# A change to a kernel

A Trainium2 kernel in raw Bass for eight cores. Each change is traced through the code before it is run; then its result is given, and at the end why.

## The inputs

From the reference program:

~~~python
D_MODEL = 2048
BATCH = 1
SEQ = 512
DEPTH = 1
GRID_W = 64
CTX_LEN = 256
EPS = 1e-6
NEG_INF = -1e30
NA_HEADS = 16
NA_HEAD_DIM = 64
NA_WIDTH = NA_HEADS * NA_HEAD_DIM
NA_WIN_H = 8
NA_WIN_W = 16
NA_QBLOCK_W = 16
NA_BAND_W = NA_QBLOCK_W + NA_WIN_W
NA_SCALE = NA_HEAD_DIM ** -0.5
MLA_HEADS = 8
MLA_NOPE_DIM = 128
MLA_ROPE_DIM = 64
MLA_V_DIM = 128
MLA_WIDTH = MLA_HEADS * MLA_V_DIM
MLA_Q_RANK = 768
MLA_KV_RANK = 512
MLA_Q_BLOCK = 128
MLA_SCALE = (MLA_NOPE_DIM + MLA_ROPE_DIM) ** -0.5
ROPE_THETA = 10000.0
PEER_HEADS = 8
PEER_N_KEYS = 128
PEER_N_EXPERTS = PEER_N_KEYS * PEER_N_KEYS
PEER_KEY_DIM = 256
PEER_TOPK = 16
PEER_TOKEN_BLOCK = 128
IN_SPLITS = (NA_WIDTH, NA_WIDTH, NA_WIDTH, MLA_Q_RANK, MLA_KV_RANK, MLA_ROPE_DIM, D_MODEL, D_MODEL)
IN_COLS = sum(IN_SPLITS)
kernel_name = 'hybrid_natten_mla_peer_dit_block'
_drawn_inputs = setup_inputs
def setup_inputs(seed: int = 0) -> dict:
    key = jax.random.key(seed)
    ks = jax.random.split(key, 24)
    f32 = jnp.float32
    L = DEPTH
    def nrm(k, shape, scale):
        return jax.random.normal(k, shape, f32) * scale
    def gain(k, shape):
        return 1.0 + 0.1 * jax.random.normal(k, shape, f32)
    return {
        'x': nrm(ks[0], (BATCH, SEQ, D_MODEL), 1.0),
        'c': nrm(ks[1], (BATCH, D_MODEL), 1.0),
        'ctx': nrm(ks[2], (BATCH, CTX_LEN, D_MODEL), 1.0),
        'c_ctx': nrm(ks[3], (D_MODEL,), 1.0),
        'w_ada': nrm(ks[4], (L, D_MODEL, 6 * D_MODEL), 0.5 * D_MODEL ** -0.5),
        'b_ada': nrm(ks[5], (L, 6 * D_MODEL), 0.01),
        'g_pre_mix': gain(ks[6], (L, D_MODEL)),
        'g_post_mix': gain(ks[7], (L, D_MODEL)),
        'g_pre_ffn': gain(ks[8], (L, D_MODEL)),
        'g_post_ffn': gain(ks[9], (L, D_MODEL)),
        'w_in': nrm(ks[10], (L, D_MODEL, IN_COLS), D_MODEL ** -0.5),
        'na_rpb': nrm(ks[11], (L, NA_HEADS, 2 * NA_WIN_H - 1, 2 * NA_WIN_W - 1), 0.1),
        'mla_g_q': gain(ks[12], (L, MLA_Q_RANK)),
        'mla_w_q_b': nrm(ks[13], (L, MLA_Q_RANK, MLA_HEADS * (MLA_NOPE_DIM + MLA_ROPE_DIM)), MLA_Q_RANK ** -0.5),
        'mla_g_kv': gain(ks[14], (L, MLA_KV_RANK)),
        'mla_w_kv_b': nrm(ks[15], (L, MLA_KV_RANK, MLA_HEADS * (MLA_NOPE_DIM + MLA_V_DIM)), MLA_KV_RANK ** -0.5),
        'w_branch_a': nrm(ks[16], (L, NA_WIDTH, D_MODEL), NA_WIDTH ** -0.5),
        'w_branch_b': nrm(ks[17], (L, MLA_WIDTH, D_MODEL), MLA_WIDTH ** -0.5),
        'w_out': nrm(ks[18], (L, D_MODEL, D_MODEL), D_MODEL ** -0.5),
        'peer_w_query': nrm(ks[19], (L, D_MODEL, PEER_HEADS * PEER_KEY_DIM), D_MODEL ** -0.5),
        'peer_subkeys': nrm(ks[20], (L, PEER_HEADS, 2, PEER_N_KEYS, PEER_KEY_DIM // 2), (PEER_KEY_DIM // 2) ** -0.5),
        'peer_u': nrm(ks[21], (L, PEER_N_EXPERTS, D_MODEL), D_MODEL ** -0.5),
        'peer_v': nrm(ks[22], (L, PEER_N_EXPERTS, D_MODEL), (PEER_HEADS * PEER_TOPK) ** -0.5),
    }
def setup_inputs(seed=0):
    import zlib
    import numpy as np
    out = dict(_drawn_inputs(seed))
    spreads = {}
    factors = {}
    for name, (base, spread) in spreads.items():
        noise = np.random.default_rng([zlib.crc32(name.encode()), seed]).standard_normal(out[name].shape)
        drawn = base * np.exp(spread * noise) if base else spread * noise
        out[name] = jnp.asarray(drawn.astype(out[name].dtype))
    for name, factor in factors.items():
        out[name] = (out[name] * factor).astype(out[name].dtype)
    return out
~~~

## The kernel

This version passes the check below. Parts that the changes do not touch are left out, as marked.

~~~python
import numpy as np
import concourse.bass as bass
from concourse import mybir
F32 = mybir.dt.float32
F32R = mybir.dt.float32r
U32 = mybir.dt.uint32
ALU = mybir.AluOpType
ACT = mybir.ActivationFunctionType
AX = mybir.AxisListType
NCORES = 8
P = 128
D = 2048
KD = D // P
OWN = 64
ROWS, GRID_W = 8, 64
COLS = GRID_W // NCORES
BAND = 24 * ROWS
CTX = 256
NKV = BAND + CTX
T = 512
TC = T + CTX
NCH = TC // P
EPS = 1e-6
MLA_SCALE = float((128 + 64) ** -0.5)
NA_SCALE = 0.125
RANK = 512
NRC = RANK // P
QRANK = 768
PAIRS = 8
MPAIRS = 4
NEXP = 16384
# ... lines 32 to 35 left out
RING = 16384
W_SEMS = 12
MOD_GROUPS = 4
FILL = [("ada2", u) for u in range(ADA2)] + [("gt2_dve", u) for u in range(GT2_DVE)]
SIZE = {"ada1": 2048, "ckv": 1024, "kpe": 1024, "ka": 2048, "va": 2048, "qa": 2048, "cq": 1536, "gate": 2048,
# ... lines 41 to 44 left out
    def take(name, *ids):
        units.extend((name, i) for i in ids)
    def filler(n):
        units.extend(next(fill) for _ in range(n))
# ... lines 49 to 108 left out
NA_GATES = dict(zip((0, 2, 3, 4, 5, 6, 7, 8), range(8, 24, 2)))
ML_UNITS = [("gate", 24), ("gate", 26), ("gate", 28), ("gate", 30), ("wa", 0), ("wa", 2)]
UNITS = unit_order()
AT = {u: n for n, u in enumerate(UNITS)}
PE_UNITS = [u for u in UNITS if u not in FILL]
PE_AT = {u: n for n, u in enumerate(PE_UNITS)}
def ring_places():
    at, places, pe_free, fill_free = 0, [], [], []
    for n, (name, _) in enumerate(UNITS):
        size = SIZE[name]
        if at + size > RING:
            at = 0
        under = [UNITS[m] for m in range(n) if places[m] < at + size and at < places[m] + SIZE[UNITS[m][0]]]
        under += UNITS[max(n - W_SEMS, 0):max(n - W_SEMS + 1, 0)]
        pe_free.append(max([PE_AT[u] + 1 for u in under if u in PE_AT], default=0))
        fill_free.append(max([FILL.index(u) + 1 for u in under if u not in PE_AT], default=0))
        places.append(at)
        at += size
    return places, pe_free, fill_free
PLACE, PE_FREE, FILL_FREE = ring_places()
FILL_BY_GROUP = (0, 0, 3, 3)
FILL_CKV = 10
FILL_KPE = 3
FILL_KPT = 10
FILL_CQ = 18
N_VEC = 58
VEC_B, VEC_PRE, VEC_GQ, VEC_GKV = 0, 32, 48, 54
U_SLOTS = V_SLOTS = 7
GT2_AT = 8
BATCH = 2
BC_SLOTS = 2
K_BANKS = (7, 0)
GATE_BANKS = (7, 4, 7, 4)
ABS_BANKS = (0, 6, 3, 5)
BRANCH_BANKS = ((4, 1), (0, 7))
def build(nc, a):
    m = {}
    def region(at, *spec):
        for name, shape, dt in spec:
            n = (4 * int(np.prod(shape[1:])) + 31) // 32 * 32
            m[name] = nc.alloc_sbuf_tensor_at(name, shape, dt, offset=at)
            at += n
        assert at <= nc.sbuf_usable_end, (spec[0][0], at, nc.sbuf_usable_end)
        return at
    fixed = region(16512,
                   ("ident", [P, P], F32), ("ones", [P, P], F32), ("halves", [P, P], F32),
                   ("iota", [P, 16], F32), ("vecs", [P, N_VEC], F32), ("cvec", [P, 2 * KD], F32), ("csig", [P, 2 * KD], F32),
                   ("csilu", [P, 2 * KD + 32], F32), ("c1", [P, KD], F32), ("mod1", [P, 32, 2], F32), ("scale1", [P, KD, 2], F32),
                   ("eps", [P, 1], F32), ("ckv_ss", [P, 8], F32), ("ckv_root", [P, 8], F32), ("ckv_rs", [P, 8], F32),
                   ("ss", [P, 8], F32), ("root", [P, 8], F32), ("rs", [P, 8], F32),
                   ("nmax", [P, 16], F32), ("nraw", [P, 4], F32), ("rsum", [P, 16], F32), ("rinv", [P, 16], F32),
                   ("own_rope", [P, 2, 32], F32), ("swap", [P, P], F32),
# ... lines 161 to 179 left out
    region(kv_at, ("q_abs", [P, MPAIRS, NRC, P], F32), ("ml_p", [P, 2, TC], F32), ("ml_pT", [P, 2, NCH, P], F32),
           ("olat", [P, 2, NRC, P], F32))
    row_at = region(vec_at, ("g1", [P, 2, 512], F32), ("scale2", [P, 2, 512], F32), ("gate2", [P, 2, 512], F32),
                    ("xo", [P, 2, 512], F32), ("shift2", [P, 2, 512], F32))
    sel_at = region(row_at, ("gt2_rows", [P, 512], F32))
# ... lines 185 to 203 left out
    N_EARLY = 4
# ... lines 205 to 209 left out
    M = type("M", (), m)
    ps = nc.alloc_psum_tensor("ps", [P, 8, 512], F32)
# ... lines 212 to 218 left out
    (c_ld, const_ld, kt_ld, acc_zero, acc_ld, fill_used, na_ld, c_stage_ld, subk_ld, out_st) = (sem(n) for n in (
        "c_loaded", "consts_loaded", "key_tables_loaded", "sums_cleared", "sums_seeded", "filler_added",
        "na_inputs_loaded", "late_inputs_loaded", "subkeys_loaded", "out_stored"))
# ... lines 222 to 234 left out
    (bm_ok, na_s, na_add, na_max, na_exp, na_rinv, na_p, na_t, na_pT, na_pv, na_o, abs_mm, abs_ok, ml_s, ml_raw, ml_max, ml_exp,
     ml_rinv, ml_p, ml_t, ml_pT, ml_pv, ml_olat, ob_ok) = (sem(n) for n in (
# ... lines 237 to 239 left out
         "ml_latent_copied", "ml_out"))
    (y_part, y_ok, y_t, yT_ok, z_sq, zn_ok, x1_ok, x1_sq, h2_ok, h2n_ok, h2_hi_ok, h2_lo_ok, h2_t, h2T_ok, gt2_rows_ok, gt2_mm, gate2_ok) = (
        sem(n) for n in ("branches_gated", "y_ready", "y_transposed", "yT_ready", "z_squares", "z_normed", "x1_ready",
                         "x1_squares", "h2_ready", "h2_normed", "h2_hi_ready", "h2_lo_ready", "h2_transposed", "h2T_ready", "gate2_rows", "gate2_spread", "gate2_ready"))
    (q_ok, pq_t, qT_ok, sc_mm, sc_ok, tk, te_ok, tex_ok, sel_ok, sel_t, idx_ok, gateT_ok, wz_zero, ident_r_ok, bc, dot_ok,
     dsum_ok, gelu_ok, wz_ok, pv_ok, f_sq, f_n, out_ok) = (sem(n) for n in (
         "query_copied", "query_transposed", "queryT_ready", "key_scores", "key_scores_copied", "topk_step", "top_scores_ready",
         "top_exp_ready", "choice_ready", "choice_transposed", "expert_rows_ready", "expert_gates_ready", "weights_cleared",
         "ident_r_ready", "h2_rows_spread", "dots_ready", "dots_added", "gelu_ready", "weights_ready", "rows_added", "ffn_squares",
         "ffn_normed", "out_ready"))
    def done(unit, i):
        return PE_AT[unit, i] + 1
    half = lambda h: slice(OWN * h, OWN * h + OWN)
    def parts(k):
        return (M.x_kv[:, k, 0:BAND], 0), (M.x_kv[:, k, BAND:NKV], 1), (M.x_rest[:, k, :], 0)
    with nc.Block() as block:
        @block.sync
        def _(sp):
            sp.dma_start(M.cvec[:, :], a["cvec"]).then_inc(c_ld, 16)
            for g in range(MOD_GROUPS):
                ks = slice(4 * g, 4 * g + 4)
                sp.dma_start(M.x_kv[:, ks, :], a["x_kvT"][:, ks, :]).then_inc(x_ld[g], 16)
                sp.dma_start(M.x_rest[:, ks, :], a["x_restT"][:, ks, :]).then_inc(x_ld[g], 16)
            for n, (name, i) in enumerate(UNITS):
                if PE_FREE[n]:
                    sp.wait_ge(unit_done, PE_FREE[n])
                if FILL_FREE[n]:
                    sp.wait_ge(fill_used, FILL_FREE[n])
                sp.dma_start(M.w[:, PLACE[n]:PLACE[n] + SIZE[name]], a[name][i]).then_inc(w_ld[n % W_SEMS], 16)
                if (name, i) == ("wa", 0):
                    sp.wait_ge(na_pv, PAIRS)
                    for t in ("g1", "scale2", "gate2", "xo"):
                        sp.dma_start(m[t][:, :, :], a[t]).then_inc(c_stage_ld, 16)
                    sp.dma_start(M.gt2_rows[:, :], a["b_gt2"]).then_inc(c_stage_ld, 16)
                if (name, i) == ("wa", 7):
                    sp.wait_ge(ml_pv, MPAIRS)
                    sp.dma_start(M.subk[:, :, :], a["subk"]).then_inc(subk_ld, 16)
            sp.wait_ge(out_ok, 1)
            sp.dma_start(a["out"], M.out[:, :, :]).then_inc(out_st, 16)
            sp.wait_ge(out_st, 16)
        @block.gpsimd
        def _(pool):
            pool.memset(M.acc[:, :, :], 0.0).then_inc(acc_zero, 1)
            pool.wait_ge(acc_zero, 1)
            pool.memset(M.kpe[:, :], 0.0).then_inc(kpe_zero, 1)
            pool.dma_start(M.acc[0:1, 0:3, :].rearrange("p s n -> p (s n)"), a["b_ada2"]).then_inc(acc_ld, 16)
            def gather(t, slots, ld, src):
                pool.indirect_dma_start(slots[t % len(slots)][:, :], None, a[src],
                                        bass.IndirectOffsetOnAxis(ap=M.idx[:, t:t + 1], axis=0)
                                        ).then_inc(ld[t % len(slots)], 16)
            pool.wait_ge(idx_ok, 1)
            for t in range(OWN + 2):
                if t == N_EARLY:
                    pool.wait_ge(unit_done, done("gt2", GT2_UNITS - 1))
                if t < OWN:
                    if t >= U_SLOTS:
                        pool.wait_ge(dot_ok, 2 * (t - U_SLOTS) + 2)
                    gather(t, u_slot, u_ld, "peer_u")
                if t >= 2:
                    if t - 2 >= V_SLOTS:
                        pool.wait_ge(pv_ok, t - 2 - V_SLOTS + 1)
                    gather(t - 2, v_slot, v_ld, "peer_v")
        @block.scalar
        def _(act):
            for name in ("ones", "ident", "vecs", "halves", "iota", "own_rope", "swap"):
                act.dma_start(m[name][:], a[name]).then_inc(const_ld, 16)
            for name in ("key_cos", "key_sin"):
# ... lines 307 to 309 left out
            for k in range(KD):
                if k % 4 == 0:
                    act.wait_ge(x_ld[k // 4], 32)
                if k >= 2:
                    act.wait_ge(sq_sum, k)
                act.activation(M.sq[:, k % 2, 0:NKV], M.x_kv[:, k, :], ACT.Square)
                act.activation(M.sq[:, k % 2, NKV:TC], M.x_rest[:, k, :], ACT.Square).then_inc(sq_ok, 1)
            act.wait_ge(ss_ok, 1)
            act.wait_ge(eps_ok, 1)
            act.activation(M.xroot[:, :], psf[:, 1024:1024 + TC], ACT.Sqrt, bias=M.eps[:, 0:1], scale=1.0 / D).then_inc(xroot_ok, 1)
            for g in range(MOD_GROUPS):
                act.wait_ge(unit_done, done("ada1", 8 * g + 7))
# ... lines 322 to 332 left out
            for c in range(NCH):
                act.activation(M.ckv_tok[:, c, :], ps[:, c, :], ACT.Square, accum_out=M.ckv_ss[:, c:c + 1]).then_inc(ckv_sq, 1)
            act.wait_ge(ckv_sq, NCH)
            act.activation(M.ckv_root[:, 0:NCH], M.ckv_ss[:, 0:NCH], ACT.Sqrt, bias=M.eps[:, 0:1], scale=1.0 / RANK
# ... lines 337 to 340 left out
            def k_copy(b):
                act.wait_ge(unit_done, done("ka", b))
                act.activation(M.kT[:, b, :], ps[:, K_BANKS[b % 2], 0:NKV], ACT.Copy).then_inc(k_ok, 1)
            def ckvT_copy(r):
                act.wait_ge(ckv_t, r + 1)
                b = 1 + 2 * (r % 2)
                act.activation(M.ckvT[:, r, :], psf[:, 512 * b:512 * b + TC], ACT.Copy,
                               scale=M.vecs[:, VEC_GKV + r:VEC_GKV + r + 1]).then_inc(ckvT_ok, 1)
# ... lines 349 to 360 left out
            def v_copy(g):
                act.wait_ge(unit_done, done("va", 4 * g + 3))
                act.activation(M.val[:, :, 512 * g:512 * g + 512], ps[:, 1:4, :], ACT.Copy)
                act.activation(M.val_end[:, g, :], ps[:, 4, 0:256], ACT.Copy).then_inc(v_ok, 1)
# ... lines 365 to 374 left out
            act.wait_ge(unit_done, done("cq", 7))
            act.activation(M.cqn[:, :], ps[:, 6, 0:384], ACT.Square, accum_out=M.ss[:, 0:1]).then_inc(cq_sq, 1)
            act.wait_ge(ssum_mm, 1)
            act.activation(M.root[:, 0:1], ps[:, 5, 0:1], ACT.Sqrt, bias=M.eps[:, 0:1], scale=1.0 / QRANK).then_inc(root_ok, 1)
            act.wait_ge(rs_ok, 1)
            act.activation(M.cqn[:, :], ps[:, 6, 0:384], ACT.Copy, scale=M.rs[:, 0:1]).then_inc(cqn_ok, 1)
            act.wait_ge(cq_t, 1)
            for c in range(6):
# ... lines 383 to 388 left out
            def gate_copy(b):
                act.wait_ge(unit_done, done("gate", 8 * b + 7))
                act.activation(M.sg[:, b // 2, b % 2, :], ps[:, GATE_BANKS[b], :], ACT.Copy).then_inc(gate_ok, 1)
# ... lines 392 to 396 left out
            def na_exp_(s):
                act.wait_ge(na_max, s + 1)
                act.activation(M.na_p[:, s % 2, :], ps[:, 6 * (s % 2), 0:NKV], ACT.Exp, bias=M.nmax[:, s:s + 1],
                               accum_out=M.rsum[:, s:s + 1]).then_inc(na_exp, 1)
            def na_pT_(s):
                act.wait_ge(na_t, s + 1)
                b = 3 + 2 * (s % 2)
                act.activation(M.na_pT[:, s % 2, 0:3, :], ps[:, b, 0:384].rearrange("p (c n) -> p c n", n=P), ACT.Copy)
                act.activation(M.na_pT[half(s % 4 // 2), s % 2, 3, :], ps[half(s % 4 // 2), b, 384:512], ACT.Copy).then_inc(na_pT, 1)
# ... lines 406 to 423 left out
            for s in range(MPAIRS + 3):
                if s == 4:
                    gate_copy(3)
                if s < MPAIRS:
# ... lines 428 to 430 left out
                    act.activation(M.ml_p[:, s % 2, :], psf[:, 1024 * (s % 2) + 64:1024 * (s % 2) + 64 + TC], ACT.Exp,
                                   bias=M.nmax[:, 8 + s:9 + s], scale=MLA_SCALE, accum_out=M.rsum[:, 8 + s:9 + s]).then_inc(ml_exp, 1)
                if 1 <= s <= MPAIRS:
                    act.wait_ge(ml_t, s)
# ... lines 435 to 444 left out
            act.wait_ge(unit_done, done("wo", 15))
            act.activation(M.zn[:, :, :], ps[:, 2:4, :], ACT.Square, accum_out=M.ss[:, 1:2]).then_inc(z_sq, 1)
            act.wait_ge(ssum_mm, 2)
            act.activation(M.root[:, 1:2], ps[:, 0, 0:1], ACT.Sqrt, bias=M.eps[:, 0:1], scale=1.0 / D).then_inc(root_ok, 1)
            act.wait_ge(x1_ok, 1)
            act.activation(M.h2[:, :, :], M.x1[:, :, :], ACT.Square, accum_out=M.ss[:, 2:3]).then_inc(x1_sq, 1)
            act.wait_ge(ssum_mm, 3)
            act.activation(M.root[:, 2:3], ps[:, 1, 0:1], ACT.Sqrt, bias=M.eps[:, 0:1], scale=1.0 / D).then_inc(root_ok, 1)
            for j in range(2):
                act.wait_ge(h2_t, j + 1)
                for h in range(2):
                    last = act.activation(M.h2T[:, 8 * j + 4 * h:8 * j + 4 * h + 4, :],
                                          ps[:, 4 + j, :].rearrange("p (c h t) -> p h c t", h=2, t=OWN)[:, h], ACT.Copy)
                last.then_inc(h2T_ok, 1)
            act.activation(M.h2_hi[:, :, :], M.h2[:, :, :], ACT.Copy).then_inc(h2_hi_ok, 1)
            act.activation(M.ident_r[:, :], M.ident[:, :], ACT.Copy).then_inc(ident_r_ok, 1)
            for j in range(2):
                act.wait_ge(unit_done, done("wq", 8 * j + 7))
                act.activation(M.q_sb[:, j, :], ps[:, 6 + j, :], ACT.Copy).then_inc(q_ok, 1)
                act.wait_ge(pq_t, j + 1)
                act.activation(M.qT[:, 4 * j:4 * j + 4, :], ps[:, 2 + j, :].rearrange("p (c n) -> p c n", n=P), ACT.Copy
                               ).then_inc(qT_ok, 1)
                act.wait_ge(sc_mm, j + 1)
                act.activation(M.sc[:, 4 * j:4 * j + 4, :], ps[:, j, :].rearrange("p (c n) -> p c n", n=P), ACT.Copy
                               ).then_inc(sc_ok, 1)
            act.wait_ge(te_ok, 2)
            act.activation(M.tex[:, :, :], M.te[:, :, :], ACT.Exp).then_inc(tex_ok, 1)
            for b in range(OWN // BATCH):
                act.wait_ge(dsum_ok, b + 1)
                ts = slice(BATCH * b, BATCH * b + BATCH)
                act.activation(M.eact[:, ts], M.dsum[:, ts], ACT.Gelu).then_inc(gelu_ok, 1)
            act.wait_ge(pv_ok, OWN)
            act.activation(M.zn[:, :, :], ps[:, 0:2, :], ACT.Square, accum_out=M.ss[:, 3:4]).then_inc(f_sq, 1)
            act.wait_ge(ssum_mm, 4)
            act.activation(M.root[:, 3:4], ps[:, 2, 0:1], ACT.Sqrt, bias=M.eps[:, 0:1], scale=1.0 / D).then_inc(root_ok, 1)
        @block.vector
        def _(dve):
            dve.memset(M.eps[:, :], EPS).then_inc(eps_ok, 1)
            dve.memset(M.csilu[:, 2 * KD:], 0.0).then_inc(csilu_ok, 1)
            dve.wait_ge(csig_ok, 1)
            dve.tensor_tensor(M.csilu[:, 0:2 * KD], M.cvec[:, :], M.csig[:, :], ALU.mult).then_inc(csilu_ok, 1)
            dve.wait_ge(csilu_ok, 2)
            dve.tensor_copy(M.c1[:, :], M.csilu[:, 0:2 * KD].rearrange("p (k c) -> p k c", c=2)[:, :, 0]).then_inc(csilu_ok, 1)
            dve.memset(M.xsum[:, :], 0.0).then_inc(sq_sum, 1)
            for k in range(KD):
                dve.wait_ge(sq_ok, k + 1)
                dve.wait_ge(sq_sum, k + 1)
                dve.tensor_tensor(M.xsum[:, :], M.xsum[:, :], M.sq[:, k % 2, :], ALU.add).then_inc(sq_sum, 1)
            dve.wait_ge(xroot_ok, 1)
            dve.reciprocal(M.xrs[:, :], M.xroot[:, :]).then_inc(xrs_ok, 1)
            dve.wait_ge(xrs_ok, 1)
            taken = [0]
            def fill(n):
                for u in range(taken[0], taken[0] + n):
                    at, (k, section) = AT[FILL[u]], (u % KD, u // KD)
                    dve.wait_ge(w_ld[at % W_SEMS], 16 * (at // W_SEMS + 1))
                    if u:
                        dve.wait_ge(fill_used, u)
                    dve.scalar_tensor_tensor(M.acc[:, section, :], M.w[:, PLACE[at]:PLACE[at] + D], M.c1[:, k:k + 1],
                                             M.acc[:, section, :], ALU.mult, ALU.add).then_inc(fill_used, 1)
                taken[0] += n
            def x_normed(k0, k1):
                for k in range(k0, k1):
                    dve.tensor_tensor(M.x_kv[:, k, :], M.x_kv[:, k, :], M.xrs[:, 0:NKV], ALU.mult)
                    dve.tensor_tensor(M.x_rest[:, k, :], M.x_rest[:, k, :], M.xrs[:, NKV:TC], ALU.mult).then_inc(xn_ok, 1)
            dve.wait_ge(const_ld, 16 * 7)
            dve.wait_ge(csilu_ok, 3)
            dve.wait_ge(acc_ld, 16)
            x_normed(0, 12)
            for g in range(MOD_GROUPS):
                ks = slice(4 * g, 4 * g + 4)
                if g == 1:
                    x_normed(12, KD)
# ... lines 518 to 520 left out
                for t in range(2):
                    kt = slice(KD * t + 4 * g, KD * t + 4 * g + 4)
                    dve.tensor_tensor(M.mod1[:, kt, :].rearrange("p (j n) c -> p j n c", n=2),
                                      ps[:, 6, 0:256].rearrange("p (n t j r) -> p t j n r", n=2, t=2, j=2)[:, t, :, :, 0:2],
                                      M.vecs[:, VEC_B + KD * t + 4 * g:VEC_B + KD * t + 4 * g + 4].rearrange("p (j n) -> p j n", n=2)
                                      .unsqueeze(3).to_broadcast([P, 2, 2, 2]), ALU.add).then_inc(mod1_ok, 1)
                dve.wait_ge(mod1_ok, 2 * g + 2)
                dve.scalar_tensor_tensor(M.scale1[:, ks, :], M.mod1[:, KD + 4 * g:KD + 4 * g + 4, :], 1.0,
                                         M.vecs[:, VEC_PRE + 4 * g:VEC_PRE + 4 * g + 4].unsqueeze(2).to_broadcast([P, 4, 2]),
                                         ALU.add, ALU.mult).then_inc(scale1_ok, 1)
                dve.wait_ge(scale1_ok, g + 1)
                for k in (4 * g, 4 * g + 2):
# ... lines 533 to 543 left out
            def rope(out, src, tmp, cos, sin, mul, mul_n, ok):
                x1, x2 = src[:, :, 0:32], src[:, :, 32:64]
                dve.tensor_tensor(tmp[0], x2, sin, ALU.mult)
                dve.tensor_tensor(tmp[1], x1, sin, ALU.mult)
                dve.tensor_tensor(out[:, :, 0:32], x1, cos, ALU.mult)
                dve.tensor_tensor(out[:, :, 32:64], x2, cos, ALU.mult).then_inc(mul, 1)
                dve.wait_ge(mul, mul_n)
                dve.tensor_tensor(out[:, :, 0:32], out[:, :, 0:32], tmp[0], ALU.subtract)
                dve.tensor_tensor(out[:, :, 32:64], out[:, :, 32:64], tmp[1], ALU.add).then_inc(ok, 1)
            dve.wait_ge(unit_done, done("kpe", 0))
            dve.wait_ge(kpe_zero, 1)
# ... lines 555 to 561 left out
            dve.wait_ge(kp_t, 1)
            dve.tensor_tensor(M.kpe_s[:, :], ps[:, 6, 0:NKV], M.key_sin[:, :], ALU.mult).then_inc(kp_mul, 1)
            dve.wait_ge(kp_mul, 1)
            dve.tensor_tensor(M.kpT[:, :], M.kpT[:, :], M.kpe_s[:, :], ALU.add).then_inc(kpT_ok, 1)
            dve.wait_ge(na_ld, 32)
            dve.tensor_tensor(M.bias[:, :, :], M.bias[:, :, :], M.mask[:, :].unsqueeze(1).to_broadcast([P, PAIRS, BAND]),
                              ALU.add).then_inc(bm_ok, 1)
            fill(FILL_CQ)
            dve.wait_ge(root_ok, 1)
            dve.reciprocal(M.rs[:, 0:1], M.root[:, 0:1]).then_inc(rs_ok, 1)
            fill(ADA2 + GT2_EARLY - taken[0])
            dve.wait_ge(unit_done, done("qb", 5))
# ... lines 574 to 577 left out
            def softmax_norm(p, exp, n, col, rinv, probs):
                dve.wait_ge(exp, n)
                dve.reciprocal(M.rinv[:, col:col + 1], M.rsum[:, col:col + 1]).then_inc(rinv, 1)
                dve.wait_ge(rinv, n)
                dve.tensor_scalar(p, p, M.rinv[:, col:col + 1], None, ALU.mult).then_inc(probs, 1)
            dve.wait_ge(bm_ok, 1)
            for s in range(PAIRS + 2):
                if s < PAIRS:
                    b = 6 * (s % 2)
                    dve.wait_ge(na_s, s + 1)
                    dve.tensor_tensor(ps[:, b, 0:BAND], ps[:, b, 0:BAND], M.bias[:, s, :], ALU.add).then_inc(na_add, 1)
                    dve.wait_ge(na_add, s + 1)
                    dve.tensor_reduce(M.nmax[:, s:s + 1], ps[:, b, 0:NKV], AX.X, ALU.max, negate=True).then_inc(na_max, 1)
# ... lines 591 to 596 left out
            for s in range(MPAIRS + 3):
                if s < MPAIRS:
# ... lines 599 to 601 left out
                    dve.wait_ge(ml_raw, s + 1)
                    dve.tensor_scalar(M.nmax[:, 8 + s:9 + s], M.nraw[:, s:s + 1], MLA_SCALE, None, ALU.mult).then_inc(ml_max, 1)
                    softmax_norm(M.ml_p[:, s % 2, :], ml_exp, s + 1, 8 + s, ml_rinv, ml_p)
                if 2 <= s < MPAIRS + 2:
# ... lines 606 to 616 left out
            dve.wait_ge(conv_mm, 1)
            dve.tensor_tensor(M.g1[:, :, :], ps[:, 2:4, :], M.g1[:, :, :], ALU.mult).then_inc(conv_ok, 1)
            dve.wait_ge(conv_mm, 2)
            dve.tensor_copy(M.shift2[:, :, :], ps[:, 5:7, :]).then_inc(conv_ok, 1)
            dve.wait_ge(sig_ok, 1)
            for j in range(2):
                dve.wait_ge(unit_done, done("wb", 4 * j + 3))
                for i in range(2):
                    dve.tensor_tensor(M.sg[:, i, j, :], M.sg[:, i, j, :], ps[:, BRANCH_BANKS[j][i], :], ALU.mult).then_inc(y_part, 1)
                dve.wait_ge(y_part, 2 * j + 2)
                dve.tensor_tensor(M.y[:, j, :], M.sg[:, 0, j, :], M.sg[:, 1, j, :], ALU.add).then_inc(y_ok, 1)
                if j == 0:
                    dve.wait_ge(conv_mm, 3)
                    dve.scalar_tensor_tensor(M.scale2[:, :, :], ps[:, 2:4, :], 1.0, M.scale2[:, :, :], ALU.add, ALU.mult
                                             ).then_inc(conv_ok, 1)
            dve.wait_ge(root_ok, 2)
            dve.reciprocal(M.rs[:, 1:2], M.root[:, 1:2]).then_inc(rs_ok, 1)
            dve.wait_ge(rs_ok, 2)
            dve.wait_ge(conv_ok, 3)
            dve.scalar_tensor_tensor(M.zn[:, :, :], ps[:, 2:4, :], M.rs[:, 1:2], M.g1[:, :, :], ALU.mult, ALU.mult).then_inc(zn_ok, 1)
            dve.wait_ge(zn_ok, 1)
            dve.tensor_tensor(M.x1[:, :, :], M.xo[:, :, :], M.zn[:, :, :], ALU.add).then_inc(x1_ok, 1)
            dve.wait_ge(root_ok, 3)
            dve.reciprocal(M.rs[:, 2:3], M.root[:, 2:3]).then_inc(rs_ok, 1)
            dve.wait_ge(rs_ok, 3)
            dve.scalar_tensor_tensor(M.h2[:, :, :], M.x1[:, :, :], M.rs[:, 2:3], M.scale2[:, :, :], ALU.mult, ALU.mult).then_inc(h2n_ok, 1)
            dve.wait_ge(h2n_ok, 1)
            dve.tensor_tensor(M.h2[:, :, :], M.h2[:, :, :], M.shift2[:, :, :], ALU.add).then_inc(h2_ok, 1)
            dve.wait_ge(h2_hi_ok, 1)
            dve.tensor_tensor(M.h2_lo[:, :, :], M.h2[:, :, :], M.h2_hi[:, :, :].bitcast(F32), ALU.subtract).then_inc(h2_lo_ok, 1)
            step = [0]
            def did(ins):
                ins.then_inc(tk, 1)
                step[0] += 1
            def after():
                dve.wait_ge(tk, step[0])
            def top16(vals, idx, src, tmp, groups):
                for g in range(groups):
# ... lines 655 to 666 left out
            for j in range(2):
                dve.wait_ge(sc_ok, j + 1)
                top16(M.topv, M.topi, M.sc[:, 4 * j:4 * j + 4, :], M.cand2, 4)
                did(dve.tensor_copy(M.topf[:, :, :], M.topi[:, :, :]))
                halves = M.topv[:, :, :].rearrange("p (q s) n -> p q s n", s=2)
                did(dve.tensor_tensor(M.cand[:, :, :].rearrange("p q (x y) -> p q x y", y=16),
                                      halves[:, :, 0, :].unsqueeze(3).to_broadcast([P, 2, 16, 16]),
                                      halves[:, :, 1, :].unsqueeze(2).to_broadcast([P, 2, 16, 16]), ALU.add))
                after()
                top16(M.tv, M.tpos, M.cand, M.cand3, 2)
# ... lines 677 to 687 left out
                for q in range(2):
                    did(dve.tensor_tensor(M.eqk[:, q], M.eq[:, q],
                                          M.topf[:, 2 * q:2 * q + 2, :].unsqueeze(2).to_broadcast([P, 2, 16, 16]), ALU.mult))
                after()
                did(dve.tensor_reduce(M.pick[:, :, :, :], M.eqk[:, :, :, :, :], AX.X, ALU.add))
                after()
                did(dve.scalar_tensor_tensor(M.sel_i[:, 2 * j:2 * j + 2, :], M.pick[:, :, 0, :], float(P), M.pick[:, :, 1, :],
                                             ALU.mult, ALU.add))
                after()
            dve.sem_inc(sel_ok, 1)
            dve.wait_ge(sel_t, 1)
            for i in range(2):
                last = dve.tensor_copy(M.idx[half(i), :], ps[half(i), 4 + 2 * i, 0:OWN])
            last.then_inc(idx_ok, 1)
            dve.wait_ge(tex_ok, 1)
            did(dve.tensor_reduce(M.tsum[:, :], M.tex[:, :, :], AX.X, ALU.add))
            after()
            did(dve.reciprocal(M.tinv[:, :], M.tsum[:, :]))
            after()
            dve.tensor_tensor(M.sel_g[:, :, :], M.tex[:, :, :], M.tinv[:, :].unsqueeze(2).to_broadcast([P, 4, 16]), ALU.mult
                              ).then_inc(sel_ok, 1)
            dve.wait_ge(sel_t, 2)
            for i in range(2):
                last = dve.tensor_copy(M.gateT[half(i), :], ps[half(i), 5 + 2 * i, 0:OWN])
            last.then_inc(gateT_ok, 1)
            dve.memset(M.wz[:, :, :], 0.0).then_inc(wz_zero, 1)
            def weigh(b):
                ts = slice(BATCH * b, BATCH * b + BATCH)
                dve.wait_ge(gelu_ok, b + 1)
                diagonal = M.wz[:, :, :].rearrange("p t s -> p (t s)")[:, BATCH * b * (OWN + 1):(BATCH * (b + 1) - 1) * (OWN + 1) + 1:OWN + 1]
                dve.tensor_tensor(diagonal, M.eact[:, ts], M.gateT[:, ts], ALU.mult).then_inc(wz_ok, 1)
            dve.wait_ge(gateT_ok, 1)
            dve.wait_ge(wz_zero, 1)
            for t in range(OWN):
                dve.wait_ge(u_ld[t % U_SLOTS], 16 * (t // U_SLOTS + 1))
                for j in range(2):
                    n = 2 * t + j
                    dve.wait_ge(bc, n + 1)
                    b = 4 + 2 * (n % BC_SLOTS)
                    rows = u_slot[t % U_SLOTS][:, 1024 * j:1024 * j + 1024]
                    dve.scalar_tensor_tensor(rows, rows, 1.0, psf[:, 512 * b:512 * b + 1024], ALU.mult, ALU.mult,
                                             accum_out=M.dots[:, t, j:j + 1]).then_inc(dot_ok, 1)
                if t % BATCH == BATCH - 1:
                    dve.wait_ge(dot_ok, 2 * t + 2)
                    ts = slice(t - BATCH + 1, t + 1)
                    dve.tensor_tensor(M.dsum[:, ts], M.dots[:, ts, 0], M.dots[:, ts, 1], ALU.add).then_inc(dsum_ok, 1)
                if t % BATCH == 0 and t:
                    weigh(t // BATCH - 1)
                if t == GT2_AT:
                    dve.wait_ge(unit_done, done("gt2", GT2_UNITS - 1))
                    for q in range(4):
                        r = slice(32 * q, 32 * q + 1)
                        last = dve.tensor_tensor(M.gt2_rows[r, :], M.gt2_rows[r, :], ps[r, 3, :], ALU.add)
                    last.then_inc(gt2_rows_ok, 1)
                if t in (GT2_AT + 4, GT2_AT + 8):
                    j = (t - GT2_AT) // 4 - 1
                    dve.wait_ge(gt2_mm, j + 1)
                    dve.tensor_tensor(M.gate2[:, j, :], ps[:, 2 + j, :], M.gate2[:, j, :], ALU.mult).then_inc(gate2_ok, 1)
            weigh(OWN // BATCH - 1)
            dve.wait_ge(root_ok, 4)
            dve.reciprocal(M.rs[:, 3:4], M.root[:, 3:4]).then_inc(rs_ok, 1)
            dve.wait_ge(rs_ok, 4)
            dve.wait_ge(gate2_ok, 2)
            dve.scalar_tensor_tensor(M.zn[:, :, :], ps[:, 0:2, :], M.rs[:, 3:4], M.gate2[:, :, :], ALU.mult, ALU.mult).then_inc(f_n, 1)
            dve.wait_ge(f_n, 1)
            dve.tensor_tensor(M.out[:, :, :], M.x1[:, :, :], M.zn[:, :, :], ALU.add).then_inc(out_ok, 1)
        @block.tensor
        def _(pe):
            def w_ready(name, i):
                n = AT[name, i]
                pe.wait_ge(w_ld[n % W_SEMS], 16 * (n // W_SEMS + 1))
                return M.w[:, PLACE[n]:PLACE[n] + SIZE[name]]
            def rows(bank, name, i, xT, k0, first, last, width=512):
                w = w_ready(name, i).rearrange("p (k h n) -> p k h n", h=2, n=width)
                n = w.shape[1]
                for k in range(n):
                    for h in range(2):
                        t = pe.matmul(ps[half(h), bank, 0:width], xT[:, k0 + k, :], w[:, k, h, :],
                                      start=first and k == 0, stop=last and k == n - 1)
                t.then_inc(unit_done, 1)
            def ada1_unit(n):
                g, i = n // 8, n % 8
                w = w_ready("ada1", n).rearrange("p (k n) -> p k n", n=1024)
                if i == 0 and g:
                    pe.wait_ge(rows_ok, g)
                for kk in range(2):
                    k = 2 * i + kk
                    for q in range(4):
                        t = pe.matmul(ps[32 * q:32 * q + 32, 7, 0:256], M.csilu[:, 2 * k:2 * k + 32], w[:, kk, 256 * q:256 * q + 256],
                                      start=(k == 0), stop=(k == KD - 1))
                t.then_inc(unit_done, 1)
            def mod_columns(g):
                pe.wait_ge(rows_ok, g + 1)
                if g:
                    pe.wait_ge(mod1_ok, 2 * g)
                for n in range(2):
                    t = pe.transpose(ps[:, 6, P * n:P * n + P], M.mrow[:, P * n:P * n + P], M.ident[:, :])
                t.then_inc(cols_ok, 1)
            def chunk(c, k):
                if P * c + P <= NKV:
                    return [(slice(0, P), M.x_kv[:, k, P * c:P * c + P])]
                if P * c >= NKV:
                    return [(slice(0, P), M.x_rest[:, k, P * c - NKV:P * c + P - NKV])]
                return [(half(0), M.x_kv[:, k, P * c:NKV]), (half(1), M.x_rest[:, k, 0:P * c + P - NKV])]
            def ckv_unit(u):
                w = w_ready("ckv", u).rearrange("p (k n) -> p k n", n=RANK)
                for i in range(2):
                    k = 2 * u + i
                    pe.wait_ge(h_odd if k % 2 else h_even, k // 2 + 1)
                    for c in range(NCH):
                        for rows_of, x in chunk(c, k):
                            t = pe.matmul(ps[rows_of, c, :], x, w[:, i, :], start=(k == 0), stop=(k == KD - 1))
                t.then_inc(unit_done, 1)
            def kpe_unit():
                w = w_ready("kpe", 0).rearrange("p (k n) -> p k n", n=64)
                for k in range(KD):
                    pe.matmul(ps[half(0), 6, 0:NKV], w[:, k, :], M.x_kv[:, k, :], start=(k == 0), stop=(k == KD - 1))
                    t = pe.matmul(ps[half(1), 6, 0:TC - NKV], w[:, k, :], M.x_rest[:, k, :], start=(k == 0), stop=(k == KD - 1))
                t.then_inc(unit_done, 1)
# ... lines 807 to 829 left out
            def k_block(b):
                w = w_ready("ka", b).rearrange("p (k n) -> p k n", n=P)
                if b == 1:
                    pe.wait_ge(ckv_ok, NCH)
                if b >= 2:
                    pe.wait_ge(k_ok, b - 1)
                for k in range(KD):
                    t = pe.matmul(ps[:, K_BANKS[b % 2], 0:NKV], w[:, k, :], M.x_kv[:, k, :],
                                  start=(k == 0), stop=(k == KD - 1))
                t.then_inc(unit_done, 1)
            def ckvT(r):
                if r >= 2:
                    pe.wait_ge(ckvT_ok, r - 1)
                for c in range(NCH):
                    at = 512 * (1 + 2 * (r % 2)) + P * c
                    t = pe.transpose(psf[:, at:at + P], M.ckv_tok[:, c, P * r:P * r + P], M.ident[:, :])
                t.then_inc(ckv_t, 1)
# ... lines 847 to 855 left out
            def own_unit(bank, name, i, width=512):
                rows(bank, name, i, M.h_own, 2 * i, i == 0, i == 7, width)
            def gate_unit(i):
                b = i // 8
                if i % 8 == 0 and b >= 2:
                    pe.wait_ge(gate_ok, b - 1)
                rows(GATE_BANKS[b], "gate", i, M.h_own, 2 * (i % 8), i % 8 == 0, i % 8 == 7)
            def square_sum(col, bank):
                pe.matmul(ps[:, bank, 0:1], M.halves[:, :], M.ss[:, col:col + 1], start=True, stop=True).then_inc(ssum_mm, 1)
            def v_unit(n):
                g, k0 = n // 4, 4 * (n % 4)
                w = w_ready("va", n).rearrange("p (k n) -> p k n", n=512)
                if g and k0 == 0:
                    pe.wait_ge(v_ok, g)
                for k in range(k0, k0 + 4):
                    for c in range(3):
                        pe.matmul(ps[:, 1 + c, :], M.x_kv[:, k, P * c:P * c + P], w[:, k - k0, :], start=(k == 0), stop=(k == KD - 1))
                    for h in range(2):
                        t = pe.matmul(ps[half(h), 4, 0:256], M.x_kv[:, k, 3 * P:NKV], w[:, k - k0, 256 * h:256 * h + 256],
                                      start=(k == 0), stop=(k == KD - 1))
                t.then_inc(unit_done, 1)
            def qb_unit(i):
                w = w_ready("qb", i)
                for h in range(2):
                    pe.matmul(ps[half(h), 5, :], M.cqT[:, i, :], w[:, 512 * h:512 * h + 512], start=(i == 0), stop=(i == 5))
                for h in range(2):
                    t = pe.matmul(ps[half(h), 6, 0:256], M.cqT[:, i, :], w[:, 1024 + 256 * h:1280 + 256 * h],
                                  start=(i == 0), stop=(i == 5))
                t.then_inc(unit_done, 1)
# ... lines 885 to 1033 left out
            def mod2_rows(section, bank):
                pe.wait_ge(fill_used, KD * (section + 1))
                for j in range(2):
                    for h in range(2):
                        at = 1024 * j + 512 * h
                        t = pe.matmul(ps[half(h), bank + j, :], M.ones[:, 0:OWN], M.acc[:, section, at:at + 512],
                                      start=True, stop=True)
                t.then_inc(conv_mm, 1)
            def transposed(x, j, bank, sem_done):
                for c in range(4):
                    t = pe.transpose(ps[:, bank, P * c:P * c + P], x[:, j, P * c:P * c + P], M.ident[:, :])
                t.then_inc(sem_done, 1)
# ... lines 1046 to 1097 left out
            def gt2_unit(i):
                w, k = w_ready("gt2", i), GT2_DVE + i
                for q in range(4):
                    t = pe.matmul(ps[32 * q:32 * q + 1, 3, :], M.c1[:, k:k + 1], w[:, 512 * q:512 * q + 512],
                                  start=False, stop=(k == KD - 1))
                t.then_inc(unit_done, 1)
            def choice(x, sel):
                pe.wait_ge(sel_ok, x + 1)
                for i in range(2):
                    t = pe.matmul(ps[half(i), 4 + x + 2 * i, 0:OWN], sel[half(i), :, :].rearrange("p c e -> p (c e)"),
                                  M.ident[half(i), half(i)], start=True, stop=True)
                t.then_inc(sel_t, 1)
            for i in range(GT2_UNITS - GT2_LATE):
                gt2_unit(i)
            choice(0, M.sel_i)
            for i in range(GT2_UNITS - GT2_LATE, GT2_UNITS):
                gt2_unit(i)
            choice(1, M.sel_g)
            def spread(t, j):
                n = 2 * t + j
                if n >= BC_SLOTS:
                    pe.wait_ge(dot_ok, n - BC_SLOTS + 1)
                for h in range(2):
                    out, pick = ps[:, 4 + 2 * (n % BC_SLOTS) + h, :], M.ident_r[:, OWN * h + t:OWN * h + t + 1].to_broadcast([P, P])
                    pe.matmul(out, pick, M.h2_hi[:, j, :], start=True, stop=False)
                    last = pe.matmul(out, pick, M.h2_lo[:, j, :], start=False, stop=True)
                last.then_inc(bc, 1)
            def add_rows(t):
                pe.wait_ge(wz_ok, t // BATCH + 1)
                pe.wait_ge(v_ld[t % V_SLOTS], 16 * (t // V_SLOTS + 1))
                for j in range(2):
                    for h in range(2):
                        at = 1024 * j + 512 * h
                        last = pe.matmul(ps[half(h), j, :], M.wz[:, t, :], v_slot[t % V_SLOTS][:, at:at + 512],
                                         start=(t == 0), stop=(t == OWN - 1))
                last.then_inc(pv_ok, 1)
            pe.wait_ge(ident_r_ok, 1)
            pe.wait_ge(h2_lo_ok, 1)
            pe.wait_ge(gateT_ok, 1)
            for t in range(OWN):
                spread(t, 0)
                spread(t, 1)
                if t in (GT2_AT + 3, GT2_AT + 7):
                    j = (t - GT2_AT) // 4
                    pe.wait_ge(gt2_rows_ok, 1)
                    for h in range(2):
                        q = 32 * (2 * j + h)
                        last = pe.matmul(ps[half(h), 2 + j, :], M.ident[:, q:q + 1].to_broadcast([P, OWN]), M.gt2_rows[:, :],
                                         start=True, stop=True)
                    last.then_inc(gt2_mm, 1)
                if t > BATCH:
                    add_rows(t - BATCH - 1)
            for t in range(OWN - BATCH - 1, OWN):
                add_rows(t)
            pe.wait_ge(f_sq, 1)
            square_sum(3, 2)
def row_form(x):
    return np.ascontiguousarray(x.reshape(OWN, 2, 2, 512).transpose(2, 0, 1, 3).reshape(P, 2, 512))
def core_tokens(c):
    own = list(range(COLS * c, COLS * c + COLS))
    start = min(max(COLS * c - 8, 0), GRID_W - BAND // ROWS)
    band = [x for x in range(start, start + BAND // ROWS) if x not in own]
    rest = [x for x in range(GRID_W) if x not in own and x not in band]
    return [np.array([(r, x) for r in range(ROWS) for x in cols]) for cols in (own, band, rest)]
def shared_arrays(b_ada, w_ada, g_pre_mix, g_post_mix, g_pre_ffn, g_post_ffn, w_in, mla_g_q, mla_w_q_b, mla_g_kv, mla_w_kv_b,
                  w_branch_a, w_branch_b, w_out, peer_w_query, peer_subkeys, peer_u, peer_v, c, c_ctx):
    con = np.ascontiguousarray
    e = np.cumsum([0, 1024, 1024, 1024, QRANK, RANK, 64, D, D])
    qa, ka, va, cq, ckv, kpe, ga, gb = (w_in[0][:, e[i]:e[i + 1]] for i in range(8))
    def by_rows(w, width=512):
        k, n = w.shape
        return con(w.reshape(k // 256, 2, P, n // (2 * width), 2, width).transpose(3, 0, 2, 1, 4, 5)).reshape(-1, P, 4 * width)
    wq = mla_w_q_b[0].reshape(6, P, MPAIRS, 2, 192)
    qb = np.concatenate([wq[..., :128].transpose(0, 1, 3, 2, 4).reshape(6, P, 1024),
                         wq[..., 128:].transpose(0, 1, 3, 2, 4).reshape(6, P, 512)], axis=2)
    wkv = mla_w_kv_b[0].reshape(RANK, 8, 256)
    pq = peer_w_query[0].reshape(D, 2, 2, 2, 2, P).transpose(0, 1, 3, 2, 4, 5).reshape(D, D)
# ... lines 1175 to 1178 left out
    return {
        "cvec": con(np.stack([c[0], c_ctx], axis=1).reshape(KD, P, 2).transpose(1, 0, 2).reshape(P, 2 * KD)),
        "ident": np.eye(P, dtype=np.float32), "ones": np.ones((P, P), np.float32),
        "halves": (h[:, None] % OWN == h[None, :] % OWN).astype(np.float32),
        "swap": con(np.kron(np.eye(2), np.kron([[0, 1], [-1, 0]], np.eye(32)))).astype(np.float32),
        "iota": np.tile(np.arange(16, dtype=np.float32), (P, 1)),
# ... lines 1185 to 1204 left out
def core_arrays(core, x, ctx, na_rpb):
# ... lines 1206 to 1208 left out
    def rotation(t):
        inv = (10000.0 ** (-np.arange(16, dtype=np.float32) / np.float32(16))).astype(np.float32)
        ang = (t.astype(np.float32)[:, :, None] * inv).reshape(len(t), 32)
        return np.stack([np.cos(ang), np.sin(ang)]).astype(np.float32)
# ... lines 1213 to 1216 left out
    def by_dim(table):
        out = np.zeros((2, 2, 32, NKV), np.float32)
        out[0], out[1, :, :, 0:TC - NKV] = table[0:NKV].T, table[NKV:TC].T
        return out.reshape(P, NKV)
# ... lines 1221 to 1223 left out
    return {
        "x_kvT": np.ascontiguousarray(xT[:, :, 0:NKV]), "x_restT": np.ascontiguousarray(xT[:, :, NKV:TC]),
        "xo": row_form(x[0][index(own)]),
        "own_rope": np.ascontiguousarray(np.tile(rotation(own), (1, 2, 1)).transpose(1, 0, 2)),
        "key_cos": by_dim(key_rope[0]), "key_sin": by_dim(key_rope[1]),
        "bias": np.ascontiguousarray(na_rpb[0][:, dy, dx].reshape(PAIRS, 2, OWN, BAND).transpose(1, 2, 0, 3).reshape(P, PAIRS, BAND)),
        "mask": np.tile(np.where((off >= 0) & (off < 16), np.float32(0), np.float32(-1e30)), (2, 1)).astype(np.float32),
    }
def program(nc, arrays):
    a = {k: nc.dram_tensor(k, x.shape, F32, kind="ExternalInput").ap() for k, x in arrays.items()}
    a["out"] = nc.dram_tensor("out", (P, 2, 512), F32, kind="ExternalOutput").ap()
    build(nc, a)
# ... lines 1236 to 1251 left out
~~~

## The check

Each version is built for the chip and then run in the instruction-level simulator with its race detector on. The run must end, and the outputs must be finite and agree with the reference within bounds. A version can fail by a data race, a semaphore race, a deadlock, NaN or inf, wrong values, a read of memory that it has not written, or a refusal by the build. The simulator fills memory that was never written with NaN and refuses most reads of bytes that still belong to an earlier tile.

## Change 1, to the kernel above

~~~diff
--- before.py
+++ after.py
@@ -135,7 +135,7 @@
 VEC_B, VEC_PRE, VEC_GQ, VEC_GKV = 0, 32, 48, 54
 U_SLOTS = V_SLOTS = 7
 GT2_AT = 8
-BATCH = 2
+LAG = 2
 BC_SLOTS = 2
 K_BANKS = (7, 0)
 GATE_BANKS = (7, 4, 7, 4)
@@ -274,9 +274,10 @@
                 if (name, i) == ("wa", 7):
                     sp.wait_ge(ml_pv, MPAIRS)
                     sp.dma_start(M.subk[:, :, :], a["subk"]).then_inc(subk_ld, 16)
-            sp.wait_ge(out_ok, 1)
-            sp.dma_start(a["out"], M.out[:, :, :]).then_inc(out_st, 16)
-            sp.wait_ge(out_st, 16)
+            for j in range(2):
+                sp.wait_ge(out_ok, j + 1)
+                sp.dma_start(a["out"][:, j, :], M.out[:, j, :]).then_inc(out_st, 16)
+            sp.wait_ge(out_st, 32)
         @block.gpsimd
         def _(pool):
             pool.memset(M.acc[:, :, :], 0.0).then_inc(acc_zero, 1)
@@ -469,12 +470,12 @@
                                ).then_inc(sc_ok, 1)
             act.wait_ge(te_ok, 2)
             act.activation(M.tex[:, :, :], M.te[:, :, :], ACT.Exp).then_inc(tex_ok, 1)
-            for b in range(OWN // BATCH):
-                act.wait_ge(dsum_ok, b + 1)
-                ts = slice(BATCH * b, BATCH * b + BATCH)
-                act.activation(M.eact[:, ts], M.dsum[:, ts], ACT.Gelu).then_inc(gelu_ok, 1)
+            for t in range(OWN):
+                act.wait_ge(dsum_ok, t + 1)
+                act.activation(M.eact[:, t:t + 1], M.dsum[:, t:t + 1], ACT.Gelu).then_inc(gelu_ok, 1)
+            act.activation(M.root[:, 4:5], M.eps[:, 0:1], ACT.Sqrt)
             act.wait_ge(pv_ok, OWN)
-            act.activation(M.zn[:, :, :], ps[:, 0:2, :], ACT.Square, accum_out=M.ss[:, 3:4]).then_inc(f_sq, 1)
+            act.activation(M.h2[:, :, :], ps[:, 0:2, :], ACT.Square, accum_out=M.ss[:, 3:4]).then_inc(f_sq, 1)
             act.wait_ge(ssum_mm, 4)
             act.activation(M.root[:, 3:4], ps[:, 2, 0:1], ACT.Sqrt, bias=M.eps[:, 0:1], scale=1.0 / D).then_inc(root_ok, 1)
         @block.vector
@@ -711,11 +712,9 @@
                 last = dve.tensor_copy(M.gateT[half(i), :], ps[half(i), 5 + 2 * i, 0:OWN])
             last.then_inc(gateT_ok, 1)
             dve.memset(M.wz[:, :, :], 0.0).then_inc(wz_zero, 1)
-            def weigh(b):
-                ts = slice(BATCH * b, BATCH * b + BATCH)
-                dve.wait_ge(gelu_ok, b + 1)
-                diagonal = M.wz[:, :, :].rearrange("p t s -> p (t s)")[:, BATCH * b * (OWN + 1):(BATCH * (b + 1) - 1) * (OWN + 1) + 1:OWN + 1]
-                dve.tensor_tensor(diagonal, M.eact[:, ts], M.gateT[:, ts], ALU.mult).then_inc(wz_ok, 1)
+            def weigh(t):
+                dve.wait_ge(gelu_ok, t + 1)
+                dve.tensor_tensor(M.wz[:, t, t:t + 1], M.eact[:, t:t + 1], M.gateT[:, t:t + 1], ALU.mult).then_inc(wz_ok, 1)
             dve.wait_ge(gateT_ok, 1)
             dve.wait_ge(wz_zero, 1)
             for t in range(OWN):
@@ -727,12 +726,9 @@
                     rows = u_slot[t % U_SLOTS][:, 1024 * j:1024 * j + 1024]
                     dve.scalar_tensor_tensor(rows, rows, 1.0, psf[:, 512 * b:512 * b + 1024], ALU.mult, ALU.mult,
                                              accum_out=M.dots[:, t, j:j + 1]).then_inc(dot_ok, 1)
-                if t % BATCH == BATCH - 1:
-                    dve.wait_ge(dot_ok, 2 * t + 2)
-                    ts = slice(t - BATCH + 1, t + 1)
-                    dve.tensor_tensor(M.dsum[:, ts], M.dots[:, ts, 0], M.dots[:, ts, 1], ALU.add).then_inc(dsum_ok, 1)
-                if t % BATCH == 0 and t:
-                    weigh(t // BATCH - 1)
+                dve.wait_ge(dot_ok, 2 * t + 2)
+                dve.tensor_tensor(M.dsum[:, t:t + 1], M.dots[:, t, 0:1], M.dots[:, t, 1:2], ALU.add).then_inc(dsum_ok, 1)
+                weigh(t)
                 if t == GT2_AT:
                     dve.wait_ge(unit_done, done("gt2", GT2_UNITS - 1))
                     for q in range(4):
@@ -743,14 +739,15 @@
                     j = (t - GT2_AT) // 4 - 1
                     dve.wait_ge(gt2_mm, j + 1)
                     dve.tensor_tensor(M.gate2[:, j, :], ps[:, 2 + j, :], M.gate2[:, j, :], ALU.mult).then_inc(gate2_ok, 1)
-            weigh(OWN // BATCH - 1)
+            dve.wait_ge(pv_ok, OWN)
+            dve.wait_ge(gate2_ok, 2)
+            dve.tensor_tensor(M.zn[:, :, :], ps[:, 0:2, :], M.gate2[:, :, :], ALU.mult).then_inc(f_n, 1)
             dve.wait_ge(root_ok, 4)
             dve.reciprocal(M.rs[:, 3:4], M.root[:, 3:4]).then_inc(rs_ok, 1)
             dve.wait_ge(rs_ok, 4)
-            dve.wait_ge(gate2_ok, 2)
-            dve.scalar_tensor_tensor(M.zn[:, :, :], ps[:, 0:2, :], M.rs[:, 3:4], M.gate2[:, :, :], ALU.mult, ALU.mult).then_inc(f_n, 1)
             dve.wait_ge(f_n, 1)
-            dve.tensor_tensor(M.out[:, :, :], M.x1[:, :, :], M.zn[:, :, :], ALU.add).then_inc(out_ok, 1)
+            for j in range(2):
+                dve.scalar_tensor_tensor(M.out[:, j, :], M.zn[:, j, :], M.rs[:, 3:4], M.x1[:, j, :], ALU.mult, ALU.add).then_inc(out_ok, 1)
         @block.tensor
         def _(pe):
             def w_ready(name, i):
@@ -1123,7 +1120,7 @@
                     last = pe.matmul(out, pick, M.h2_lo[:, j, :], start=False, stop=True)
                 last.then_inc(bc, 1)
             def add_rows(t):
-                pe.wait_ge(wz_ok, t // BATCH + 1)
+                pe.wait_ge(wz_ok, t + 1)
                 pe.wait_ge(v_ld[t % V_SLOTS], 16 * (t // V_SLOTS + 1))
                 for j in range(2):
                     for h in range(2):
@@ -1145,9 +1142,9 @@
                         last = pe.matmul(ps[half(h), 2 + j, :], M.ident[:, q:q + 1].to_broadcast([P, OWN]), M.gt2_rows[:, :],
                                          start=True, stop=True)
                     last.then_inc(gt2_mm, 1)
-                if t > BATCH:
-                    add_rows(t - BATCH - 1)
-            for t in range(OWN - BATCH - 1, OWN):
+                if t >= LAG:
+                    add_rows(t - LAG)
+            for t in range(OWN - LAG, OWN):
                 add_rows(t)
             pe.wait_ge(f_sq, 1)
             square_sum(3, 2)
~~~

### Trace

1. The hunks, in order.
 - Constants: `BATCH = 2` goes, `LAG = 2` comes.
 - SP: the output store becomes two stores by `j`, waiting `out_ok` 1 and 2, with a final `out_st` wait of 32.
 - ACT: Gelu per token on `dsum`/`eact` (`dsum_ok`, `gelu_ok`); a new Sqrt from `eps` into `root[:, 4:5]`; the final Square of banks 0 and 1 writes `h2` instead of `zn`.
 - DVE: `weigh(t)` per token on `wz[:, t, t:t+1]`; `dsum` per token; `weigh(t)` in the same trip.
 - DVE tail: waits `pv_ok` 64 and `gate2_ok` 2, reads banks 0 and 1 times `gate2` into `zn`, then the reciprocal, then two `out` halves.
 - PE: `add_rows` waits `wz_ok` t+1 and runs `LAG` behind.

2. Is any use of `BATCH` left behind? Its printed uses in ACT, `weigh`, the dot loop, `add_rows` and the PE loop are all replaced. The omitted lines cannot be examined for another.

3. Per-token chain, t=0.
 - DVE runs two dots (`dot_ok` 1, 2), waits `dot_ok` 2, and adds `dots[:, 0, 0:1]` and `dots[:, 0, 1:2]` (`dsum_ok` 1).
 - ACT waits `dsum_ok` 1, runs Gelu, `gelu_ok` 1.
 - DVE `weigh(0)` waits `gelu_ok` 1, writes `wz[:, 0, 0:1]`, `wz_ok` 1.
 - At t=30 the values are `dot_ok` 62, `dsum_ok` 31, `gelu_ok` 31, `wz_ok` 31. At t=63 they are 128, 64, 64, 64.
 - All operands of the `dsum` add, the Gelu and `weigh` are [P, 1]. The diagonal element of token t is t*(OWN+1) in the flat view, which is `[t, t]`, so the addressing matches the old slice. `wz` was cleared, and `dve.wait_ge(wz_zero, 1)` precedes the loop.

4. Could DVE waiting for ACT inside the trip deadlock? ACT's Gelu t needs only `dsum_ok` t+1, issued just before. PE `spread(t, 0)` needs `dot_ok` 2t-1 and `spread(t, 1)` needs 2t, both from token t-1's dots, which precede `weigh(t-1)`. No cycle here.

5. `add_rows`, by trip. At t=2 it runs token 0, at t=3 token 1, at t=63 token 61, then `range(62, 64)` runs 62 and 63. All 64 run once and in order, with `start` at 0 and `stop` at 63. Token t-2 needs `wz_ok` t-1, given in DVE trip t-2, and DVE reaches it without anything from PE trip t. `pv_ok` ends at 64.

6. Do the gathers close a cycle? Pool trip t fetches `u` t after `dot_ok` 2(t-7)+2, then `v` t-2 after `pv_ok` t-8. For t=9 that is `dot_ok` 6 and `pv_ok` 1. PE trip 9 needs v row 7; row 0 was added in PE trip 2. For t=65, v 63 needs `pv_ok` 57, already given when token 56 is added. Closed.

7. Do the gate2 steps still meet? DVE at t=8 updates `gt2_rows` and gives `gt2_rows_ok`. PE at t=11 waits for it, writes bank 2 and gives `gt2_mm` 1 before `add_rows(9)`. DVE at t=12 waits `gt2_mm` 1. The second goes through bank 3 at 15 and 16. `add_rows` uses banks 0 and 1, whose earlier score copies lie before `gateT_ok`, which PE waited for.

8. The extra Sqrt: `root` is [P, 8], so column 4 is in bounds. `eps` was written at the start and `act.wait_ge(eps_ok, 1)` came earlier. No printed line reads column 4, and the real Sqrt writes column 3. Harmless.

9. The Square now writes `h2`. Its readers were the in-place DVE add of `shift2`, the PE transposes, the ACT copy to `h2_hi` and the DVE subtraction to `h2_lo`. PE passed `pe.wait_ge(h2_lo_ok, 1)` before any `pv_ok`, and ACT waits `pv_ok` 64, so they are ordered. The placement of `h2` is in omitted lines; if it shared bytes with the row slots, their reads also end before `pv_ok` 64. An overlap with live tensors cannot be judged.

10. Output arithmetic: `zn` = z*gate2, then `out` = `zn`*rs + `x1`, the same function regrouped. `f_n` 1 and `rs_ok` 4 are both waited. The first operation has one PSUM input, the last two have both inputs in SBUF at partition 0. DVE's two `out_ok` increments come in queue order from a strict FIFO engine, and each store waits for its own half. `out_st` is waited only at 32, the full total, so sharing it between two DMAs does no harm.

11. Who reads banks 0 and 1 at the tail? ACT: `act.wait_ge(pv_ok, OWN)`, then Square of `ps[:, 0:2, :]`. DVE: `dve.wait_ge(pv_ok, OWN)`, `dve.wait_ge(gate2_ok, 2)`, then `tensor_tensor` of `ps[:, 0:2, :]`. `gate2_ok` reached 2 at t=16 and is DVE's own, so both engines are released by the same increment.

12. Is one read ordered behind the other by anything? ACT's Square gives `f_sq`, which only PE waits for; DVE waits `root_ok` 4 only after its own read. DVE's read gives `f_n`, which ACT never waits for. The last `wz_ok` precedes both reads. Before the change, `root_ok` 4 stood ahead of DVE's read and followed Square, `f_sq`, the sum and the root. That wait now stands behind the read.

13. Does read against read matter? No bytes are altered, and with Square writing `h2` the SBUF outputs are disjoint. But the Trainium skill's PSUM page states that any two engines on the same bank and quadrant at once raise `PSUM_COLLISION`, a ScalarE read with a VectorE read included, and that readers mostly get wrong data. Each read covers 1024 columns on all 128 partitions, starting at bank 0 with the same release. The overlap is practically sure.

14. Is PE's later write a second conflict? `square_sum(3, 2)` writes bank 2 after `f_sq`, while DVE may still be in banks 0 and 1: different banks. ACT's read of bank 2 is also apart.

15. Ranking: the per-token pipeline, the counts and the values close. The fault left is the unordered ACT and DVE access to banks 0 and 1 after `pv_ok` 64, a PSUM bank conflict on practically every schedule. The doubt is only whether the checker counts two reads as a conflict. The forecast is a data race at that pair.

Verdict before the run: it fails with a data race (chance of passing: 32 in 100).

### Result

The version failed with a data race.

~~~text
PsumBankConflict: PSUM bank conflict (core 0): DVE READ(ps) and the earlier Activation READ(ps) both use PSUM bank 0, partitions 0-31, and nothing orders them: the earlier instruction is Activation instruction #245 and engine DVE is only synchronized with Activation instructions through #243.
Prior Instruction I-1780 : ACT Activation wait:S[rows_added]>=64 out=[dt.float32@h2_124_set:[[1024, 128], [1, 1024]], dt.float32@ss_64_set+3:[[8, 128], [1, 1]]] in=[dt.float32@ps_set:[[4096, 128], [1, 1024]], 0, 1, 0] func=ActivationFunctionType.Square  update:S[ffn_squares]++1
Current Instruction I-3015 : DVE TensorTensor wait:S[gate2_ready]>=2 out=[dt.float32@zn_122_set:[[1024, 128], [1, 1024]]] in=[dt.float32@ps_set:[[4096, 128], [1, 1024]], dt.float32@gate2_115_set:[[1024, 128], [1, 1024]]] op=AluOpType.mult  update:S[ffn_normed]++1
~~~

## Trying a fix

Step 12 found it: after `rows_added` 64, Activation #245 (I-1780) and DVE I-3015 read bank 0 unordered; DVE is synchronized only through #243. DVE's read must follow `ffn_squares` 1, given by the Square; a wait there restores the order that the old `root_ok` 4 wait gave.

~~~diff
--- before.py
+++ after.py
@@ -741,4 +741,5 @@
                     dve.tensor_tensor(M.gate2[:, j, :], ps[:, 2 + j, :], M.gate2[:, j, :], ALU.mult).then_inc(gate2_ok, 1)
             dve.wait_ge(pv_ok, OWN)
+            dve.wait_ge(f_sq, 1)
             dve.wait_ge(gate2_ok, 2)
             dve.tensor_tensor(M.zn[:, :, :], ps[:, 0:2, :], M.gate2[:, :, :], ALU.mult).then_inc(f_n, 1)
~~~

`f_sq` reaches 1 only when the Square has finished, so DVE's read of banks 0 and 1 comes after it. The Square waits only for `pv_ok` 64, so no cycle arises, and PE's own wait on `f_sq` is unaffected. PE and ACT then use bank 2 while DVE reads banks 0 and 1. The remaining doubt is a fault behind the first, such as the unprinted placement of `h2` or the split store. Chance of passing: 92 in 100.

The patched version passed the check.

The run confirms that ordering DVE's read behind the Square was enough; the patched version was not run on a chip. The patch cures the fault. It gives up any overlap of the Square with DVE's multiply, which can still run beside the sum and the root. `dve.wait_ge(pv_ok, OWN)` is now redundant. The reverse order, `act.wait_ge(f_n, 1)` before the Square, was another place. The doubts over `h2` and the split store did not come true in this run.

## Why change 1 failed

The deciding rule is the one on the Trainium skill's PSUM page: two engines on one bank and quadrant at once collide, a ScalarE read with a VectorE read included. Before the change, DVE's wait for the root stood ahead of its read, and the root follows the Square through `f_sq` and `ssum_mm`. By that page a chip would be harmed too if the reads overlap: an error status and mostly wrong data.

The trace in hindsight. The forecast was right. Steps 11 and 12 decided it, and step 13 supplied the rule. The result settles the doubt of step 15, "whether the checker counts two reads as a conflict": it does. Steps 2 and 9 left omitted lines open, the former on other uses of `BATCH`, the latter on where `h2` lies; the patched version keeps both the constants and the Square into `h2`, and it passed, which answers both for the simulator.

To carry over. When a PSUM read is moved ahead of a wait in a kernel with hand-placed semaphores, check whether that wait was the only order against another engine's access to the same bank and 32-partition quadrant, and count two unordered reads there, one by ScalarE and one by VectorE, as a conflict.
